# A change to a kernel

A Trainium2 kernel in raw Bass. Each change is traced through the code before it is run; then its result is given, and at the end why.

## The inputs

From the reference program:

~~~python
D_MODEL = 1024
BATCH = 1
SEQ = 256
DEPTH = 2
N_META = 16
DN_HEADS = 4
DN_DK = 128
DN_DV = 128
DN_CONV = 5
DN_CHUNK = 64
DIFF_HEADS = 4
DIFF_D = 64
DIFF_DV = 2 * DIFF_D
MLA_HEADS = 4
MLA_NOPE = 128
MLA_ROPE = 64
MLA_DV = 128
MLA_Q_RANK = 256
MLA_KV_RANK = 128
ROPE_THETA = 10000.0
T5_BUCKETS = 32
T5_MAX_DIST = 128
Q_BLOCK = 128
D_MIX = DN_HEADS * DN_DV + DIFF_HEADS * DIFF_DV + MLA_HEADS * MLA_DV
IN_SPLITS = (
    DN_HEADS * DN_DK,
    DN_HEADS * DN_DK,
    DN_HEADS * DN_DV,
    DN_HEADS * DN_DV,
    2 * DN_HEADS,
    2 * DN_HEADS,
    2 * DIFF_HEADS * DIFF_D,
    2 * DIFF_HEADS * DIFF_D,
    DIFF_HEADS * DIFF_DV,
    MLA_Q_RANK,
    MLA_KV_RANK,
    MLA_ROPE,
)
IN_COLS = 2 * DN_HEADS * DN_DK + 2 * DN_HEADS * DN_DV + 4 * DN_HEADS + 4 * DIFF_HEADS * DIFF_D + DIFF_HEADS * DIFF_DV + MLA_Q_RANK + MLA_KV_RANK + MLA_ROPE
D_FF = 2816
N_EXPERTS = 8
TOP_K = 2
D_FF_EXPERT = 3584
RMS_EPS = 1e-6
~~~

The reference program's inputs, by name, type and shape:

~~~text
x: float32 [1, 256, 1024]
meta_tokens: float32 [16, 1024]
rel_bias_table: float32 [32, 4]
attn_norm_w: float32 [2, 1024]
w_in: float32 [2, 1024, 4048]
dn_conv_w: float32 [2, 5, 1536]
dn_a_log: float32 [2, 2, 4]
dn_dt_bias: float32 [2, 2, 4]
dn_norm_w: float32 [2, 128]
diff_q_norm_w: float32 [2, 64]
diff_k_norm_w: float32 [2, 64]
diff_lambda: float32 [2, 4, 64]
diff_subln_w: float32 [2, 128]
mla_q_lat_norm_w: float32 [2, 256]
mla_w_uq: float32 [2, 256, 768]
mla_kv_lat_norm_w: float32 [2, 128]
mla_w_ukv: float32 [2, 128, 1024]
mla_q_norm_w: float32 [2, 192]
mla_k_norm_w: float32 [2, 192]
w_out: float32 [2, 1536, 1024]
ffn_norm_w: float32 [2, 1024]
ffn_w_gate: float32 [1, 1024, 2816]
ffn_w_up: float32 [1, 1024, 2816]
ffn_w_down: float32 [1, 2816, 1024]
router_w: float32 [1, 1024, 8]
moe_w_gate: float32 [1, 8, 1024, 3584]
moe_w_up: float32 [1, 8, 1024, 3584]
moe_w_down: float32 [1, 8, 3584, 1024]
~~~

## The kernel

This version passes the check below. Parts that the changes do not touch are left out, as marked.

~~~python
import math
from contextlib import ExitStack
import numpy as np
import concourse.bass as bass
from concourse import mybir
F32 = mybir.dt.float32
F32R = mybir.dt.float32r
ALU = mybir.AluOpType
ACT = mybir.ActivationFunctionType
AX = mybir.AxisListType
P = 128
D = 1024
KT = D // P
SEQ = 256
META = 16
T = SEQ + META
DEPTH = 2
H = 4
# ... lines 19 to 21 left out
MR = 64
# ... lines 23 to 28 left out
NEXP = 8
FE = 3584
EPS = 1e-6
BUCKETS = 32
# ... lines 33 to 40 left out
NPAR = 93
M_ID, M_ONE, M_B64, M_B16, M_TRI, M_TRIM = 0, 1, 2, 3, 4, 6
M_LV = 7
# ... lines 44 to 49 stand in the diff
PART = UNIT // 2
SPLITS = 4
def shape_constants():
    j, i = np.meshgrid(np.arange(P), np.arange(P), indexing="ij")
    mats = np.zeros((P, NMAT, P), np.float32)
    mats[:, M_ID] = j == i
    mats[:, M_ONE] = 1
# ... lines 57 to 69 left out
    rot = np.zeros((MR, 2, T), np.float32)
    rot[:, 0] = np.tile(np.cos(ang), (2, 1))
    rot[:, 1] = np.tile(np.sin(ang), (2, 1))
    turn = np.zeros((MR, MR), np.float32)
# ... lines 74 to 88 left out
    onehot = (bucket[None] == np.arange(BUCKETS)[:, None]).astype(np.float32)
# ... lines 90 to 111 left out
class Steps:
    def __init__(self, sem, names):
        self.sem, self.names, self.turn = sem, {n: i + 1 for i, n in enumerate(names)}, -1
        self.order, self.n = list(names), 0
    def begin(self, layer):
        self.turn, self.n = layer, 0
    def mark(self, inst, *name):
        assert self.order[self.n] == name, (self.order[self.n], name)
        self.n += 1
        inst.then_inc(self.sem, 1)
    def wait(self, eng, layer, *name):
        eng.wait_ge(self.sem, layer * len(self.order) + self.names[name])
class Chain:
    def __init__(self, eng, sem):
        self.eng, self.sem, self.n = eng, sem, 0
    def __call__(self, inst):
        self.n += 1
        inst.then_inc(self.sem, 1)
        self.eng.wait_ge(self.sem, self.n)
# ... lines 131 to 203 left out
def program(nc, a, out):
    ctx = ExitStack()
    with ctx:
        def sem(name):
            return ctx.enter_context(nc.semaphore(name))
        at = [((nc.sbuf_base + 63) // 64) * 64]
        def sb(name, shape, dt=F32, offset=None):
            size = int(np.prod(shape[1:])) * 4
            if offset is None:
                offset = at[0]
                at[0] += (size + 31) // 32 * 32
                assert at[0] <= nc.sbuf_usable_end, (name, at[0])
            return nc.alloc_sbuf_tensor_at(name, list(shape), dt, offset=offset)
# ... lines 217 to 222 left out
        u_hi = sb("u_hi", [P, KT, T], F32R)
        u_lo = sb("u_lo", [P, KT, T], F32R)
        mats = sb("mats", [P, NMAT, P])
        rot = sb("rot", [MR, 2, T])
        turn = sb("turn", [MR, MR])
        small = sb("small", [P, 33 + P])
        iota = sb("iota", [P, P])
# ... lines 230 to 236 stand in the diff
        router = sb("router", [P, KT, NEXP])
        crowd = sb("crowd", [P, 1], mybir.dt.int32)
# ... lines 239 to 250 left out
        qkv = put("qkv", [P, 12, T])
# ... lines 252 to 274 left out
        k_tok = put("k_tok", [P, 2, H, P])
        v_tok = put("v_tok", [P, 2, H, P])
        kk = put("kk", [P, 2, H, P])
        qk = put("qk", [P, 2, H, P])
# ... lines 279 to 312 left out
        onehot = put("onehot", [BUCKETS, 544])
        table = put("table", [BUCKETS, H])
        table_b = put("table_b", [BUCKETS, H, P])
        f_rows = put("f_rows", [P, H, 544])
# ... lines 317 to 336 left out
        ye_hi = put("ye_hi", [P, D], F32R)
        ye_f = put("ye_f", [P, D])
# ... lines 339 to 343 left out
        ecol = put("ecol", [P, 2, 2])
        gslot = put("gslot", [P, 1])
# ... lines 346 to 351 stand in the diff
        mla_w_in = sem("mla_w_in")
        router_in = sem("router_in")
        out_sent = sem("out_sent")
        raw_full = [sem(f"raw_full{i}") for i in range(RAW_SLOTS)]
        hi_ready, lo_ready, half_used = sem("hi_ready"), sem("lo_ready"), sem("half_used")
        evac = {"act": sem("evacuated_act"), "dve": sem("evacuated_dve")}
        conv_done, conv_act = sem("conv_done"), sem("conv_act")
        pads_done = sem("pads_done")
        squares_ready, squares_used = sem("squares_ready"), sem("squares_used")
        stat_filled, log_taken, rstd_ready, rstd_used = (sem(x) for x in ("stat_filled", "log_taken", "rstd_ready", "rstd_used"))
        u32_ready, uhi_ready, ulo_ready = sem("u32_ready"), sem("uhi_ready"), sem("ulo_ready")
        hid_ready = sem("hid_ready")
        dve_chain, act_chain = sem("dve_chain"), sem("act_chain")
        init_pe, init_dve = sem("init_pe"), sem("init_dve")
        dn_pe, dn_act, dn_dve = (Steps(sem(f"dn_{e}"), o) for e, o in zip(("pe", "act", "dve"), dn_orders()))
        df, ml = [], []
        for l in range(DEPTH):
            o = attention_orders(len(QUERIES[l]), [("lam",)], [("lam",)], [("lam_p",), ("lam",)])
            df.append([Steps(sem(f"df{l}_{e}"), x) for e, x in zip(("pe", "act", "dve"), o)])
# ... lines 371 to 376 left out
            ml.append([Steps(sem(f"ml{l}_{e}"), x) for e, x in zip(("pe", "act", "dve"), o)])
        fr_pe = Steps(sem("fr_pe"), [("logits",)] + [("u", q) for q in range(4)] + [("h", q) for q in range(4)] + [("rank",)])
        fr_act = Steps(sem("fr_act"), [("u", q) for q in range(4)] + [("h", q) for q in range(4)] + [("gate_exp",)])
        fr_dve = Steps(sem("fr_dve"), [("logits",), ("top",)] + [("u", q) for q in range(4)] + [("mask",), ("slots",)])
        silu_done, eh_ready, turned, et_hi_ready, et_ready = (sem(x) for x in (
            "silu_done", "eh_ready", "turned", "et_hi_ready", "et_ready"))
        sel_ready, gathered, xe_hi_ready, xe_lo_ready, sel_turned, scatter_zeroed = (sem(x) for x in (
            "sel_ready", "gathered", "xe_hi_ready", "xe_lo_ready", "sel_turned", "scatter_zeroed"))
        crowd_ready, moe_done = sem("crowd_ready"), sem("moe_done")
        ecol_ready, gslot_ready = sem("ecol_ready"), sem("gslot_ready")
        sel_t_ready, ye_f_ready, ye_hi_ready, ye_ready, scattered, acc_added = (sem(x) for x in (
# ... lines 388 to 391 left out
        bc = lambda ap, axis, n: ap.unsqueeze(axis).to_broadcast(
            list(ap.shape[:axis]) + [n] + list(ap.shape[axis:]))
        heads = lambda ap: ap.rearrange("p (h n) -> p h n", h=H)
        def level_cols(x, n, odd, hh=None):
# ... lines 396 to 398 left out
        units, groups = [], []
# ... lines 400 to 406 left out
        plan = []
        for l in range(DEPTH):
# ... lines 409 to 422 left out
            if l == 0:
                for g in range(11):
                    for kind, consumer in (("gate", "act"), ("up", "dve")):
                        src = a[f"ffn_w_{kind}"][0, :, 256 * g:256 * g + 256].rearrange("(k p) n -> p k n", p=P)
                        ph[kind].append(group(consumer, [unit(KT, 256, (0, src))]))
                for g in range(4):
                    mem = []
                    for k0, nk in ((0, 8), (8, 7), (15, 7)):
                        src = a["ffn_w_down"][0, k0 * P:(k0 + nk) * P, 256 * g:256 * g + 256].rearrange("(k p) n -> p k n", p=P)
# ... lines 432 to 436 left out
        for u, (_, _, pieces) in enumerate(units):
            arrived[u % RAW_SLOTS] += 16 * len(pieces)
            raw_target.append(arrived[u % RAW_SLOTS])
        def raw_view(u):
            nk, width, _ = units[u]
            return raw[:, u % RAW_SLOTS, 0:nk * width].rearrange("p (k n) -> p k n", k=nk)
        def half(u, i):
            nk, width, _ = units[u]
# ... lines 445 to 447 left out
        def w_view(tiles, u, i):
            n, _, nk, r = half(u, i)
# ... lines 450 to 454 left out
        def moe_stream(sp):
            def load(n, slot, dst_k, src):
                sp.wait_ge(lo_ready, 2 * (n - RAW_SLOTS + 1))
                v = raw[:, slot, :].rearrange("p (k n) -> p k n", k=dst_k)
                sp.dma_start(v, src).then_inc(raw_full[slot], 16)
            def wide(w, e, c, half):
                v = a[w][0].rearrange("e (k p) (c n) -> e c p k n", p=P, n=512)
                return v[e, c, :, 4 * half:4 * half + 4, :]
# ... lines 463 to 483 left out
            sp.wait_ge(crowd_ready, 1)
            with sp.If(sp.value_load(crowd[0:1, 0:1], min_val=0, max_val=1) > 0):
# ... lines 486 to 491 stand in the diff
                v = raw_view(u)
                for c0, src in pieces:
                    sp.dma_start(v[:, :, c0:c0 + src.shape[2]], src).then_inc(raw_full[u % RAW_SLOTS], 16)
            moe_stream(sp)
            sp.wait_ge(moe_done, 1)
            sp.dma_start(out[0].rearrange("(t p) n -> p t n", p=P), acc[:, :, :]).then_inc(out_sent, 16)
# ... lines 498 to 510 stand in the diff
            for hh in range(H):
                skew = bass.AP(scratch.tensor, hh * P * 544 + (T - 1 - SKEW), [[543, P], [1, SKEW_W]])
                pool.dma_start(bias[:, hh, :], skew).then_inc(bias_in, 16)
# ... lines 514 to 519 left out
        def _(act):
            split = [0]
            stat = [0]
            n_u = [0]
            def hi_upto(u):
                while split[0] <= min(u, NU - 1):
                    n = split[0]
                    act.wait_ge(raw_full[n % RAW_SLOTS], raw_target[n])
                    for i in range(2):
                        q, _, _, r = half(n, i)
                        if q >= SPLITS:
                            act.wait_ge(half_used, q - SPLITS + 1)
                        nc.scalar.activation(w_hi[q % SPLITS][:, 0:r.shape[1]], r, ACT.Copy).then_inc(hi_ready, 1)
                    split[0] += 1
            def root(cs, scale, bias_col=61):
# ... lines 535 to 543 stand in the diff
                nc.scalar.activation(lt, lt, ACT.Exp, bias=cols[:, bias_col:bias_col + 1],
                                     scale=-0.5).then_inc(rstd_ready, 1)
            def hi_of_u(c0, src):
                for k in range(KT):
                    n_u[0] += 1
                    act.wait_ge(u32_ready, n_u[0])
                    nc.scalar.activation(u_hi[:, k, c0:T], src[:, k, c0:T], ACT.Copy).then_inc(uhi_ready, 1)
# ... lines 551 to 562 stand in the diff
                for j, g in enumerate(plan[l]["in"]):
                    u = groups[g][1][-1]
                    hi_upto(min(u + 1, groups[plan[l]["in"][-1]][1][-1]))
# ... lines 566 to 583 left out
                    elif j < 14:
                        dst = (dq if j < 12 else dk)[:, 2 * (j % 2):2 * (j % 2) + 2, :]
                        fin = nc.scalar.activation(dst, b, ACT.Copy)
                    else:
                        hf = 256 * (j - 14)
                        for t, (_, m) in enumerate(KEYS):
                            fin = nc.scalar.activation(dv[0:m, t, hf:hf + 256],
                                                       ps[0:m, 2 * (g % 2) + t // 2, 256 * (t % 2):256 * (t % 2) + 256], ACT.Copy)
                    fin.then_inc(evac["act"], 1)
                    if l == 0 and j == 1:
                        act.wait_ge(bias_sent, 16)
# ... lines 595 to 600 stand in the diff
                root(cs, 1.0 / KVRANK)
                for i in range(8):
                    root(cs, 1.0 / 64)
# ... lines 604 to 607 left out
                act.wait_ge(evac["act"], groups[plan[l]["in"][9]][2])
# ... lines 609 to 648 left out
                for name, i in S.order[1:]:
# ... lines 650 to 657 left out
                    else:
                        pe_s.wait(act, 0, "turn", nq * i + nq - 1)
# ... lines 660 to 668 left out
                for k, (_, what, i) in enumerate(S.order[:15]):
# ... lines 670 to 673 left out
                    else:
                        dst = {"qn": mqn, "qr": mqr, "kn": mkn}[what]
# ... lines 676 to 681 left out
                for name, i in S.order[15:]:
# ... lines 683 to 690 left out
                    else:
                        pe_s.wait(act, 0, "turn", nq * i + nq - 1)
# ... lines 693 to 702 left out
                if l == 0:
                    hi_of_u(c0, u32)
                    for j, g in enumerate(plan[l]["gate"]):
# ... lines 706 to 708 left out
                        if j >= 2:
                            act.wait_ge(evac["dve"], groups[plan[l]["up"][j - 2]][2])
# ... lines 711 to 715 left out
            for q in range(8):
                what, t, hf = "uh"[q // 4], q // 2 % 2, q % 2
                fr_pe.wait(act, 0, what, q % 4)
                dst = (x_hi if what == "u" else acc)[:, t, 512 * hf:512 * hf + 512]
# ... lines 720 to 722 left out
            def hi(q0, j, m):
                slot = mslot(j // 2)
                if j % 2 == 0:
                    act.wait_ge(raw_full[slot], arrived[slot] + 16 * (m + 1))
                act.wait_ge(half_used, q0 + j - SPLITS + 1)
                nc.scalar.activation(w_hi[(2 * NU + j) % SPLITS][:, :], raw[:, slot, PART * (j % 2):PART * (j % 2) + PART],
                                     ACT.Copy).then_inc(hi_ready, 1)
# ... lines 730 to 733 left out
            def et_high(item, c, q_down):
                act.wait_ge(turned, 7 * item + c + 1 + 1)
                act.wait_ge(half_used, q_down)
                nc.scalar.activation(et_hi[:, :, :], heads(ps[:, 2, :]), ACT.Copy).then_inc(et_hi_ready, 1)
            def xe_high(g):
                act.wait_ge(gathered, 3 * g + 1)
                nc.scalar.activation(xe_hi[:, :, :].rearrange("p (b k) n -> p b (k n)", b=2), ps[:, 5:7, :],
                                     ACT.Copy).then_inc(xe_hi_ready, 1)
            def chunk(item, c, q):
                for j in range(8, 20):
                    if j == 16:
                        silu(item, c, q + 11)
                        et_high(item, c - 1, q + 8)
                    hi(q, j, 7 * item + c - (j < 12))
            def experts(pas):
                xe_high(pas * (NEXP + 1))
                with act.Fori(0, NEXP) as e:
# ... lines 751 to 761 stand in the diff
                    act.wait_ge(sel_turned, item + 1)
                    nc.scalar.activation(sel_t[:, :, :], ps[:, 5, 0:2 * P].rearrange("p (t n) -> p t n", t=2),
                                         ACT.Copy).then_inc(sel_t_ready, 1)
                    with act.Fori(2, 6) as c:
                        chunk(item, c, q0 + (c - 1) * 12)
# ... lines 767 to 779 left out
                act.wait_ge(ye_f_ready, (pas + 1) * (NEXP + 1))
                nc.scalar.activation(ye_hi[:, :], ye_f[:, :], ACT.Copy).then_inc(ye_hi_ready, 1)
# ... lines 782 to 786 left out
        def _(dve):
# ... lines 788 to 794 left out
            def lo_upto(u):
                while split[0] <= min(u, NU - 1):
                    n = split[0]
                    for i in range(2):
                        q, _, _, r = half(n, i)
                        dve.wait_ge(hi_ready, q + 1)
                        V.tensor_tensor(w_lo[q % SPLITS][:, 0:r.shape[1]], r, w_hi[q % SPLITS][:, 0:r.shape[1]].bitcast(F32),
                                        ALU.subtract).then_inc(lo_ready, 1)
                    split[0] += 1
            used_n = [0]
            def squares(*tiles):
                for i, t in enumerate(tiles):
                    g = len(pieces)
                    if g >= 4:
                        dve.wait_ge(*pieces[g - 4])
                    V.tensor_tensor(sq[0:t.shape[0], g % 4, 0:t.shape[1]], t, t, ALU.mult).then_inc(squares_ready, 1)
                    if i < len(tiles) - 1:
                        used_n[0] += 1
                        pieces.append((squares_used, used_n[0]))
                    else:
                        jobs[0] += 1
                        pieces.append((stat_filled, jobs[0]))
            def factor(cs):
# ... lines 818 to 830 stand in the diff
                r = factor(cs)
                for k in range(KT):
                    V.scalar_tensor_tensor(dst[:, k, cs], h[:, k, cs], par[:, l, col + k:col + k + 1], r,
                                           ALU.mult, ALU.mult).then_inc(u32_ready, 1)
                V.memset(cols[:, 59:60], 0.0).then_inc(rstd_used, 1)
            def model_low(c0, src):
                for k in range(KT):
                    ulo[0] += 1
                    dve.wait_ge(uhi_ready, ulo[0])
                    i = V.tensor_tensor(u_lo[:, k, c0:T], src[:, k, c0:T], u_hi[:, k, c0:T].bitcast(F32), ALU.subtract)
                    i.then_inc(ulo_ready, 1)
            for c, v in ((60, EPS), (61, 0.0), (62, math.log(P ** -0.5)), (63, 1.0)):
                i = V.memset(cols[:, c:c + 1], v)
# ... lines 844 to 869 stand in the diff
                        dve.wait_ge(conv_act, 6 * l + j - 1)
                    for tap in range(TAPS):
                        for t in range(2):
                            w = p_(C_CONV + tap * 12 + 2 * j + t)
                            src = cin[:, j % 2, t, tap:tap + T]
                            dst = cacc[:, j % 2, t, :]
# ... lines 876 to 886 left out
                dve.wait_ge(evac["act"], groups[plan[l]["in"][-1]][2])
                dve.wait_ge(conv_act, 6 * (l + 1))
                def unit_len(i):
                    def go():
                        r = factor(cs)
                        V.tensor_tensor(qkv[:, i, :], qkv[:, i, :], r, ALU.mult).then_inc(rstd_used, 1)
                    return go
                def weighted(parts):
                    def go():
# ... lines 896 to 899 left out
                        i.then_inc(rstd_used, 1)
# ... lines 901 to 933 left out
                V.tensor_scalar(mm_t["T"][:, :], mat(M_TRIM), g_m, None, ALU.mult)
# ... lines 935 to 938 left out
                S.mark(V.tensor_scalar(mm_t["DT"][:, :], ps[:, 7, 0:P], cols[:, 44:45], 0.0, ALU.subtract, ALU.min), "m_diff")
# ... lines 940 to 943 left out
                link(V.tensor_tensor(X["DT"], X["DT"], mat(M_TRIM), ALU.mult))
                V.tensor_tensor(X["PT"], mt[:, 3, :], X["DT"], ALU.mult)
                link(V.tensor_tensor(X["AT"], mt[:, 2, :], X["DT"], ALU.mult))
                link(V.tensor_tensor(X["AT"], X["AT"], ps[:, 7, P:2 * P], ALU.mult))
                V.tensor_scalar(X["Vb"], mt[:, 1, :], b_m, None, ALU.mult)
# ... lines 949 to 958 left out
                        S.mark(V.tensor_tensor(X["T"], ident, ps[:, 1, 0:P], ALU.subtract), "m_T", 0)
# ... lines 960 to 962 left out
                        S.mark(V.tensor_tensor(X["T"], X["T"], ps[:, 3, 0:P], ALU.subtract), "m_T", n)
# ... lines 964 to 970 left out
                for s in range(2):
                    tiles = [s, 1 - s]
                    tok = [slice(META + P * t, META + P * t + P) for t in tiles]
                    B = [{k: v[:, :, :] for k, v in batch[d].items()} for d in range(2)]
                    gd = [gcol[:, tiles[d], 0, 4 * d:4 * d + 4] for d in range(2)]
                    bd = [gcol[:, tiles[d], 1, 4 * d:4 * d + 4] for d in range(2)]
                    for d in range(2):
                        V.tensor_tensor(B[d]["T"], bc(mat(M_TRI + d), 1, H), bc(gd[d], 2, P), ALU.mult)
                        S.mark(V.tensor_tensor(B[d]["TT"], bc(ident, 1, H), bc(bd[d], 2, P), ALU.mult), "rows", s, d)
                    for d in range(2):
# ... lines 981 to 984 left out
                        S.mark(V.tensor_copy(cols[:, c + 8:c + 12], ps[:, b + 2, 4:8]), "cols", s, d)
                        for hh in range(H):
                            i = V.tensor_scalar(B[d]["DT"][:, hh], ps[:, b, P * hh:P * hh + P], cols[:, c + hh:c + hh + 1],
                                                0.0, ALU.subtract, ALU.min)
                        S.mark(i, "diff", s, d)
# ... lines 990 to 1006 stand in the diff
                    for n in range(LEVELS):
                        for d in range(2):
# ... lines 1009 to 1013 left out
                                i = V.tensor_tensor(B[d]["T"], bc(ident, 1, H), heads(ps[:, b, :]), ALU.subtract)
# ... lines 1015 to 1022 left out
                                    "p (c i) -> p c i", i=1 << n), ALU.subtract)
                            S.mark(i, "T", s, n, d)
                            if n < LEVELS - 1:
# ... lines 1026 to 1031 stand in the diff
                        link(V.tensor_tensor(B[d]["T"], heads(ps[:, b + 3, :]), bc(cols[:, c + 12:c + 16], 2, P), ALU.mult))
                        S.mark(V.tensor_tensor(B[d]["Vb"], B[d]["Vb"], B[d]["T"], ALU.add), "r", s, d)
                    for d in range(2):
                        pe_w("out", s, d)
                        src = heads(ps[:, 4 * d + 2, :])
# ... lines 1037 to 1050 left out
                def finish(src, tile, w, cs_, gate):
                    def go():
# ... lines 1053 to 1055 left out
                        i.then_inc(rstd_used, 1)
                        dve.wait_ge(rstd_used, applied[0])
# ... lines 1058 to 1075 left out
                for name, i in S.order[2:]:
# ... lines 1077 to 1088 left out
                    elif name == "probs":
# ... lines 1090 to 1092 left out
                        if i >= 2:
                            pe_s.wait(dve, 0, "turn", i - 2)
# ... lines 1095 to 1115 left out
                def norm_k(hh):
                    def go():
                        r = factor(cs)
                        V.scalar_tensor_tensor(mkn[:, hh, :], mkn[:, hh, :], p_(C_MK), r, ALU.mult, ALU.mult)
                        V.tensor_tensor(mkr[:, hh, :], kr_w[:, :], r[0:MR], ALU.mult).then_inc(rstd_used, 1)
# ... lines 1121 to 1160 left out
                dve.wait_ge(evac["dve"], groups[plan[l]["out"][-1]][2])
                model_norm(l, C_FFN, c0, u32)
                if l == 0:
                    dve.wait_ge(u32_ready, ulo[0] + KT)
                    model_low(c0, u32)
                    for j, g in enumerate(plan[l]["up"]):
                        u = groups[g][1][0]
                        lo_upto(u + 1)
                        dve.wait_ge(evac["act"], groups[plan[l]["gate"][j]][2])
# ... lines 1170 to 1172 left out
                        dve.wait_ge(evac["dve"], groups[g][2])
# ... lines 1174 to 1184 left out
            wide = lambda c: bc(c, 2, NEXP)
# ... lines 1186 to 1224 left out
            def lo(q0, j):
                dve.wait_ge(hi_ready, q0 + j + 1)
                V.tensor_tensor(w_lo[(2 * NU + j) % SPLITS][:, :], raw[:, mslot(j // 2), PART * (j % 2):PART * (j % 2) + PART],
                                w_hi[(2 * NU + j) % SPLITS][:, :].bitcast(F32), ALU.subtract).then_inc(lo_ready, 1)
# ... lines 1229 to 1245 left out
            def xe_low(g, half):
                dve.wait_ge(gathered, 3 * g + 2 + half)
                V.tensor_copy(xe_lo[:, 4 * half:4 * half + 4, :], heads(ps[:, (7, 5)[half], :])).then_inc(xe_lo_ready, 1)
            def outputs(q_end):
                dve.wait_ge(half_used, q_end)
                V.tensor_scalar(ye_f[:, :].rearrange("p (b n) -> p b n", b=2), ps[:, 3:5, :], gslot[:, 0:1], None,
                                ALU.mult).then_inc(ye_f_ready, 1)
            def outputs_low(k):
                dve.wait_ge(ye_hi_ready, k + 1)
                V.tensor_tensor(ye_lo[:, :], ye_f[:, :], ye_hi[:, :].bitcast(F32), ALU.subtract).then_inc(ye_ready, 1)
            def add_scattered(k):
                dve.wait_ge(scattered, k + 1)
                dve.wait_ge(acc_added, k + 1)
                for t in range(2):
                    for hf in range(2):
# ... lines 1261 to 1270 stand in the diff
            def experts(pas):
                g0 = pas * (NEXP + 1)
# ... lines 1273 to 1275 left out
                V.tensor_scalar(sel_t[:, :, :], bc(iota[:, :], 1, 2), 0.0, None, ALU.mult)
# ... lines 1277 to 1287 left out
                xe_low(g0, 0)
                xe_low(g0, 1)
                with dve.Fori(0, NEXP) as e:
# ... lines 1291 to 1306 stand in the diff
                        chunk(item, c, q0 + (c - 1) * 12)
                    q = q0 + 60
                    select(g + 1, pas, e + 1)
                    for j in range(8, 20):
# ... lines 1311 to 1314 left out
                        if j == 18:
                            xe_low(g + 1, 0)
                        lo(q, j)
                    q = q0 + 72
                    hidden(item, 6, q + 3)
# ... lines 1320 to 1328 stand in the diff
                add_scattered(last)
            experts(0)
# ... lines 1331 to 1335 left out
        def _(pe):
            mm = nc.tensor.matmul
            stat = [0]
# ... lines 1339 to 1343 left out
            def sums(rows, which=M_ONE, width=T):
                k = stat[0]
                stat[0] += 1
                if k >= 2:
                    pe.wait_ge(log_taken, k - 1)
# ... lines 1349 to 1354 left out
            def bank_free(g):
                if g >= 2:
                    consumer, _, count = groups[g - 2]
                    pe.wait_ge(evac[consumer], count)
            def stream(g, x, cs, kt0=None):
# ... lines 1360 to 1362 left out
                for ui, u in enumerate(mem):
                    before = sum(units[v][0] for v in mem[:ui])
                    for i in range(2):
                        q, k0, nk, _ = half(u, i)
# ... lines 1367 to 1369 left out
                        for t in range(2):
                            for k in range(nk):
                                ws = slice(P * t, P * t + P)
                                last = three(ps[:, 2 * (g % 2) + t, 0:width], (hi_v[:, k, ws], lo_v[:, k, ws]),
# ... lines 1374 to 1388 stand in the diff
                cs = slice(0, T)
                cso = slice(c0, T)
                qt = QUERIES[l]
                nq = len(qt)
                sums([P] * KT)
# ... lines 1394 to 1399 stand in the diff
                    bank_free(g)
                    u = groups[g][1][0]
                    wv = [(w_view(w_hi, u, i), w_view(w_lo, u, i)) for i in range(2)]
                    pe.wait_ge(lo_ready, 2 * u + 2)
                    for t, (k0, m) in enumerate(KEYS):
                        o = ps[0:m, 2 * (g % 2) + t // 2, 256 * (t % 2):256 * (t % 2) + 256]
                        for k in range(KT):
                            w_h, w_l = wv[k // 4]
                            last = three(o, (u_hi[:, k, k0:k0 + m], u_lo[:, k, k0:k0 + m]), (w_h[:, k % 4, :], w_l[:, k % 4, :]),
# ... lines 1409 to 1414 stand in the diff
                sums([P])
                for i in range(8):
                    sums([P], M_B64)
# ... lines 1418 to 1422 left out
                pe.wait_ge(evac["act"], groups[plan[l]["in"][-1]][2])
                pe.wait_ge(log_taken, stat[0])
# ... lines 1425 to 1432 left out
                for t in range(2):
                    tok = slice(META + P * t, META + P * t + P)
# ... lines 1435 to 1476 left out
                for s in range(2):
                    tiles = [s, 1 - s]
                    tok = [slice(META + P * t, META + P * t + P) for t in tiles]
                    B = [{k: v for k, v in batch[d].items()} for d in range(2)]
# ... lines 1481 to 1608 left out
                for hh in range(H):
                    pe.wait_ge(rstd_used, before + hh + 1)
# ... lines 1611 to 1639 left out
            pe.wait_ge(log_taken, stat[0])
            for t in range(2):
                tok = slice(META + P * t, META + P * t + P)
# ... lines 1643 to 1645 left out
            for q in range(8):
# ... lines 1647 to 1649 left out
                tok = slice(META + P * t, META + P * t + P)
                for k in range(4):
                    src = (u32 if what == "u" else h)[:, 4 * hf + k, tok]
# ... lines 1653 to 1665 left out
            def wide(q0, j0, bank):
                for i in range(4):
                    pe.wait_ge(lo_ready, q0 + j0 + i + 1)
                    wh, wl = pair(j0 + i, 2)
                    for k in range(2):
                        kt = 2 * i + k
                        last = three(ps[:, bank, :], (xe_hi[:, kt, :], xe_lo[:, kt, :]), (wh[:, k, :], wl[:, k, :]),
                                     kt == 0, kt == KT - 1)
                    last.then_inc(half_used, 1)
            def tall(q0, j0, first, last_one):
                for f in range(4):
                    pe.wait_ge(lo_ready, q0 + j0 + f + 1)
                    wh, wl = pair(j0 + f, 1)
                    for b in range(2):
                        cb = slice(512 * b, 512 * b + 512)
                        last = three(ps[:, 3 + b, :], (et_hi[:, f, :], et_lo[:, f, :]), (wh[:, 0, cb], wl[:, 0, cb]),
                                     first and f == 0, last_one and f == 3)
                    last.then_inc(half_used, 1)
            def turn_hidden(item, c):
                pe.wait_ge(eh_ready, 7 * item + c + 1 + 1)
                pe.wait_ge(et_ready, 7 * item + c + 1)
# ... lines 1687 to 1695 stand in the diff
                pe.wait_ge(et_ready, 7 * item + c + 1)
                tall(q, 16, first, False)
            def gather(src, half, bank):
                for k in range(4):
                    for t in range(2):
                        i = mm(ps[:, bank, P * k:P * k + P], src[:, t, P * (4 * half + k):P * (4 * half + k) + P], sel[:, t, :],
# ... lines 1702 to 1719 left out
            def experts(pas):
                g0 = pas * (NEXP + 1)
                if pas:
                    pe.wait_ge(acc_added, g0 + 1)
                gather_most(g0)
                gather_rest(g0)
                with pe.Fori(0, NEXP) as e:
                    item = pas * NEXP + e
                    g = item + pas
                    q0 = 2 * (NU + item * EU)
# ... lines 1730 to 1739 stand in the diff
                        i = mm(ps[:, 6, 0:1], sel[:, t, :].bitcast(F32), ecol[:, 1, t:t + 1], start=(t == 0), stop=(t == 1))
                    i.then_inc(sel_turned, 1)
                    with pe.Fori(2, 6) as c:
                        chunk(item, c, q0 + (c - 1) * 12, False)
# ... lines 1744 to 1780 left out
~~~

## The check

Each version is built for the chip and then run in the instruction-level simulator with its race detector on. The run must end, and the outputs must be finite and agree with the reference within bounds. A version can fail by a data race, a semaphore race, a deadlock, NaN or inf, wrong values, a read of memory that it has not written, or a refusal by the build. The simulator fills memory that was never written with NaN and refuses most reads of bytes that still belong to an earlier tile.

## Change 1, to the kernel above

~~~diff
--- before.py
+++ after.py
@@ -44,6 +44,7 @@
 NMAT = M_LV + 2 * LEVELS
 EXP_LN = "natural_log_exp_and_others"
 RAW_SLOTS = 6
+FACTORS = 3
 FRONT = (2, 3, 6, 7)
 SCATTER = (5, 6, 7, 2)
 UNIT = 2048
@@ -230,7 +231,7 @@
         par = sb("par", [P, DEPTH, NPAR])
         bias = sb("bias", [P, H, SKEW_W])
         sq = sb("sq", [P, 4, T])
-        rstd = sb("rstd", [P, 2, T])
+        rstd = sb("rstd", [P, FACTORS, T])
         lam = sb("lam", [P, 8])
         cols = sb("cols", [P, 64])
         gcol = sb("gcol", [P, 2, 2, 8])
@@ -346,6 +347,7 @@
         assert mark[0] <= u32_at
         ps = ctx.enter_context(nc.psum_tensor("ps", [P, 8, 512], F32))
         scratch = nc.dram_tensor("bias_rows", (H, P, 544), F32, kind="Internal").ap()
+        first_in = sem("first_in")
         consts_in = sem("consts_in")
         h_in = sem("h_in")
         bias_sent, bias_in = sem("bias_sent"), sem("bias_in")
@@ -486,6 +488,8 @@
                 experts(1)
         @block.sync
         def _(sp):
+            sp.dma_start(h[:, :, 0:META], a["meta_t"].rearrange("(k p) n -> p k n", p=P)).then_inc(h_in, 16)
+            sp.dma_start(h[:, :, META:T], a["x_t"].rearrange("(k p) n -> p k n", p=P)).then_inc(h_in, 16)
             for u, (nk, width, pieces) in enumerate(units):
                 if u >= RAW_SLOTS:
                     sp.wait_ge(lo_ready, 2 * (u - RAW_SLOTS + 1))
@@ -498,13 +502,13 @@
             sp.wait_ge(out_sent, 16)
         @block.gpsimd
         def _(pool):
-            for dst, src in ((mats[:, :, :], a["c_mats"]), (rot[:, :, :], a["c_rot"]), (turn[:, :], a["c_turn"]),
+            for dst, src in ((par[:, :, :], a["params"].rearrange("l p n -> p l n")),
+                             (mats[:, 0:M_B64, :], a["c_mats"][:, 0:M_B64, :])):
+                pool.dma_start(dst, src).then_inc(first_in, 16)
+            for dst, src in ((mats[:, M_B64:NMAT, :], a["c_mats"][:, M_B64:NMAT, :]), (rot[:, :, :], a["c_rot"]), (turn[:, :], a["c_turn"]),
                              (small[:, :], a["c_small"]), (iota[:, :], a["c_iota"]),
-                             (par[:, :, :], a["params"].rearrange("l p n -> p l n")),
                              (onehot[:, :], a["c_onehot"]), (table[:, :], a["rel_bias_table"])):
                 pool.dma_start(dst, src).then_inc(consts_in, 16)
-            pool.dma_start(h[:, :, 0:META], a["meta_t"].rearrange("(k p) n -> p k n", p=P)).then_inc(h_in, 16)
-            pool.dma_start(h[:, :, META:T], a["x_t"].rearrange("(k p) n -> p k n", p=P)).then_inc(h_in, 16)
             pool.wait_ge(init_dve, 6)
             pool.dma_start(scratch.rearrange("h p n -> p h n"), f_rows[:, :, :]).then_inc(bias_sent, 16)
             pool.wait_ge(bias_sent, 16)
@@ -535,9 +539,9 @@
                 k = stat[0]
                 stat[0] += 1
                 act.wait_ge(stat_filled, k + 1)
-                if k >= 2:
-                    act.wait_ge(rstd_used, k - 1)
-                lt = rstd[:, k % 2, cs]
+                if k >= FACTORS:
+                    act.wait_ge(rstd_used, k - FACTORS + 1)
+                lt = rstd[:, k % FACTORS, cs]
                 nc.scalar.activation(lt, ps[:, 4 + k % 2, 0:cs.stop - cs.start], ACT.Ln,
                                      bias=cols[:, 60:61], scale=scale).then_inc(log_taken, 1)
                 act.wait_ge(log_taken, k + 1)
@@ -551,12 +555,12 @@
             def conv_silu(l, j):
                 act.wait_ge(conv_done, 6 * l + j + 1)
                 nc.scalar.activation(qkv[:, 2 * j:2 * j + 2, :], cacc[:, j % 2, :, :], ACT.Silu).then_inc(conv_act, 1)
-            act.wait_ge(consts_in, 16 * 8)
             act.wait_ge(init_dve, 1)
             for l in range(DEPTH):
                 c0 = FIRST[l]
                 cs = slice(0, T)
-                hi_upto(groups[plan[l]["in"][1]][1][0])
+                if l:
+                    hi_upto(groups[plan[l]["in"][1]][1][0])
                 nc.scalar.preload_act_table_set(EXP_LN)
                 root(cs, 1.0 / D)
                 hi_of_u(0, u32a)
@@ -595,6 +599,8 @@
                     if 1 <= j <= 6:
                         conv_silu(l, j - 1)
                 nc.scalar.preload_act_table_set(EXP_LN)
+                if l == 0:
+                    act.wait_ge(consts_in, 16 * 6)
                 for i in range(8):
                     root(cs, 1.0, 62 if i < 4 else 61)
                 root(cs, 1.0 / QRANK)
@@ -751,11 +757,10 @@
                     item = pas * NEXP + e
                     g = item + pas
                     q0 = 2 * (NU + item * EU)
-                    for j in range(4):
-                        hi(q0, j, 7 * item)
-                    act.wait_ge(ye_f_ready, g + 1)
-                    nc.scalar.activation(ye_hi[:, :], ye_f[:, :], ACT.Copy).then_inc(ye_hi_ready, 1)
-                    for j in range(4, 8):
+                    for j in range(8):
+                        if j == 4:
+                            act.wait_ge(ye_f_ready, g + 1)
+                            nc.scalar.activation(ye_hi[:, :], ye_f[:, :], ACT.Copy).then_inc(ye_hi_ready, 1)
                         hi(q0, j, 7 * item)
                     silu(item, 0, q0 + 3)
                     chunk(item, 1, q0)
@@ -818,13 +823,13 @@
                 k = applied[0]
                 dve.wait_ge(rstd_ready, k + 1)
                 applied[0] += 1
-                return rstd[:, k % 2, cs]
+                return rstd[:, k % FACTORS, cs]
             def norm_jobs(todo):
-                for i, (tiles, _) in enumerate(todo):
-                    squares(*tiles)
-                    if i:
-                        todo[i - 1][1]()
-                todo[-1][1]()
+                for i in range(len(todo) + 2):
+                    if i < len(todo):
+                        squares(*todo[i][0])
+                    if i >= 2:
+                        todo[i - 2][1]()
             def model_norm(l, col, c0, dst):
                 cs = slice(c0, T)
                 squares(*[h[:, k, cs] for k in range(KT)])
@@ -844,26 +849,30 @@
             i.then_inc(init_dve, 1)
             for c, primed in enumerate((eh_ready, turned, et_ready, acc_added)):
                 V.memset(cols[:, 54 + c:55 + c], 0.0).then_inc(primed, 1)
-            dve.wait_ge(consts_in, 16 * 8)
-            V.tensor_copy(table_b[:, :, :], bc(table[:, :], 2, P)).then_inc(init_dve, 1)
-            for hh in range(H):
-                dve.wait_ge(init_pe, hh + 1)
-                V.tensor_copy(f_rows[:, hh, :].rearrange("p (b n) -> p b n", b=2),
-                              ps[:, 2 * (hh % 2):2 * (hh % 2) + 2, 0:T]).then_inc(init_dve, 1)
             dve.wait_ge(h_in, 32)
+            dve.wait_ge(first_in, 32)
             for l in range(DEPTH):
                 c0 = FIRST[l]
                 cs = slice(0, T)
                 lam_init = 0.8 - 0.6 * math.exp(-0.3 * l)
                 p_ = lambda c, rows=P: par[0:rows, l, c:c + 1]
-                lo_upto(groups[plan[l]["in"][1]][1][0])
                 if l:
+                    lo_upto(groups[plan[l]["in"][1]][1][0])
                     dve.wait_ge(evac["dve"], groups[plan[l - 1]["down"][-1]][2])
                 model_norm(l, C_ATT, 0, u32a)
                 V.memset(cin[:, :, :, 0:2], 0.0)
                 V.memset(cin[:, :, :, 2 + T:4 + T], 0.0).then_inc(pads_done, 1)
                 dve.wait_ge(u32_ready, ulo[0] + KT)
                 model_low(0, u32a)
+                if l == 0:
+                    lo_upto(groups[plan[l]["in"][0]][1][0])
+                    dve.wait_ge(consts_in, 16 * 6)
+                    V.tensor_copy(table_b[:, :, :], bc(table[:, :], 2, P)).then_inc(init_dve, 1)
+                    lo_upto(groups[plan[l]["in"][1]][1][0])
+                    for hh in range(H):
+                        dve.wait_ge(init_pe, hh + 1)
+                        V.tensor_copy(f_rows[:, hh, :].rearrange("p (b n) -> p b n", b=2), ps[:, 4 + 2 * (hh % 2):6 + 2 * (hh % 2), 0:T]
+                                      ).then_inc(init_dve, 1)
                 def conv(j):
                     dve.wait_ge(evac["act"], groups[plan[l]["in"][j]][2])
                     if j >= 2:
@@ -990,17 +999,20 @@
                     for d in range(2):
                         c, b, t = 16 * d, 4 * d, tiles[d]
                         act_w("expcols", s, d)
-                        V.tensor_tensor(B[d]["QE"], qkv[:, 0:4, tok[d]], B[d]["QE"], ALU.mult)
-                        V.tensor_tensor(B[d]["KW"], k_tok[:, t, :, :], bc(cols[:, c + 4:c + 8], 2, P), ALU.mult)
-                        V.tensor_tensor(B[d]["Vb"], v_tok[:, t, :, :], bc(bd[d], 2, P), ALU.mult)
                         link(V.tensor_tensor(B[d]["DT"], B[d]["DT"], bc(mat(M_TRI + d), 1, H), ALU.mult))
-                        V.tensor_tensor(B[d]["PT"], qk[:, t, :, :], B[d]["DT"], ALU.mult)
                         link(V.tensor_tensor(B[d]["AT"], kk[:, t, :, :], B[d]["DT"], ALU.mult))
                         V.scalar_tensor_tensor(cols[:, c + 12:c + 16], bd[d], -1.0, cols[:, c:c + 4], ALU.mult, ALU.mult)
                         S.mark(V.tensor_tensor(B[d]["AT"], B[d]["AT"], heads(ps[:, b + 1, :]), ALU.mult), "prod", s, d)
                     def mask(n, d):
                         S.mark(V.tensor_tensor(B[d]["M"], B[d]["AT"], bc(mat(M_LV + LEVELS * d + n), 1, H), ALU.mult),
                                "mask", s, n, d)
+                    later = []
+                    for d in range(2):
+                        c, t = 16 * d, tiles[d]
+                        later += [(B[d]["Vb"], v_tok[:, t, :, :], bc(bd[d], 2, P)),
+                                  (B[d]["PT"], qk[:, t, :, :], B[d]["DT"]),
+                                  (B[d]["QE"], qkv[:, 0:4, tok[d]], B[d]["QE"]),
+                                  (B[d]["KW"], k_tok[:, t, :, :], bc(cols[:, c + 4:c + 8], 2, P))]
                     for d in range(2):
                         own("prod", s, d)
                         mask(0, d)
@@ -1026,6 +1038,9 @@
                                 if n == 0:
                                     own("T", s, 0, d)
                                 mask(n + 1, d)
+                        if n < 4:
+                            for _ in range(2):
+                                V.tensor_tensor(*later.pop(0), ALU.mult)
                     for d in range(2):
                         c, b = 16 * d, 4 * d
                         pe_w("ks", s, d)
@@ -1261,10 +1276,12 @@
                         part = acc[:, t, 512 * hf:512 * hf + 512]
                         i = V.tensor_tensor(part, part, ps[:, SCATTER[2 * t + hf], :], ALU.add)
                 i.then_inc(acc_added, 1)
-            def chunk(item, c, q):
+            def chunk(item, c, q, scattered_before=None):
                 for j in range(8, 20):
                     if j == 12:
                         hidden(item, c - 1, q + 7)
+                        if scattered_before is not None:
+                            add_scattered(scattered_before)
                     if j == 16:
                         et_low(item, c - 1)
                     lo(q, j)
@@ -1291,16 +1308,13 @@
                     item = pas * NEXP + e
                     g = item + pas
                     q0 = 2 * (NU + item * EU)
-                    for j in range(4):
+                    for j in range(8):
+                        if j == 3:
+                            outputs(q0)
+                        if j == 5:
+                            outputs_low(g)
                         lo(q0, j)
-                    outputs(q0)
-                    lo(q0, 4)
-                    outputs_low(g)
-                    lo(q0, 5)
-                    lo(q0, 6)
-                    add_scattered(g)
-                    lo(q0, 7)
-                    chunk(item, 1, q0)
+                    chunk(item, 1, q0, g)
                     dve.wait_ge(sel_turned, item + 1)
                     V.tensor_copy(gslot[:, :], ps[:, 6, 0:1]).then_inc(gslot_ready, 1)
                     with dve.Fori(2, 6) as c:
@@ -1320,9 +1334,9 @@
                     lo(q, 8)
                     lo(q, 9)
                     lo(q, 10)
-                    xe_low(g + 1, 1)
                     et_low(item, 6)
                     lo(q, 11)
+                    xe_low(g + 1, 1)
                 outputs(2 * (NU + (pas + 1) * NEXP * EU))
                 last = g0 + NEXP
                 outputs_low(last)
@@ -1374,15 +1388,16 @@
                                              (x[0][:, k0 + k, cs], x[1][:, k0 + k, cs]),
                                              k0 + k == 0, ui == len(mem) - 1 and i == 1 and k == nk - 1)
                         last.then_inc(half_used, 1)
-            pe.wait_ge(consts_in, 16 * 8)
-            pe.wait_ge(init_dve, 2)
-            for hh in range(H):
-                if hh >= 2:
-                    pe.wait_ge(init_dve, hh + 1)
-                for b in range(2):
-                    i = mm(ps[:, 2 * (hh % 2) + b, 0:T], table_b[:, hh, :], onehot[:, T * b:T * b + T], start=True, stop=True)
-                i.then_inc(init_pe, 1)
-            pe.wait_ge(init_dve, 6)
+            def bias_rows():
+                pe.wait_ge(log_taken, stat[0])
+                pe.wait_ge(init_dve, 2)
+                for hh in range(H):
+                    if hh >= 2:
+                        pe.wait_ge(init_dve, hh + 1)
+                    for b in range(2):
+                        i = mm(ps[:, 4 + 2 * (hh % 2) + b, 0:T], table_b[:, hh, :], onehot[:, T * b:T * b + T], start=True, stop=True)
+                    i.then_inc(init_pe, 1)
+            pe.wait_ge(first_in, 32)
             n_u = [0]
             for l in range(DEPTH):
                 c0 = FIRST[l]
@@ -1394,6 +1409,8 @@
                 n_u[0] += KT
                 pe.wait_ge(ulo_ready, n_u[0])
                 for j, g in enumerate(plan[l]["in"]):
+                    if l == 0 and j == 1:
+                        bias_rows()
                     if j < 14:
                         stream(g, (u_hi, u_lo), cs)
                         continue
@@ -1409,6 +1426,9 @@
                                          k == 0, k == KT - 1)
                             if t == 2 and k % 4 == 3:
                                 last.then_inc(half_used, 1)
+                if l == 0:
+                    pe.wait_ge(consts_in, 16 * 6)
+                    pe.wait_ge(init_dve, 6)
                 for i in range(8):
                     sums([P])
                 sums([P, P])
@@ -1687,9 +1707,11 @@
                 for f in range(4):
                     i = nc.tensor.transpose(ps[:, 2, P * f:P * f + P], eh[:, P * f:P * f + P], ident)
                 i.then_inc(turned, 1)
-            def chunk(item, c, q, first):
+            def chunk(item, c, q, first, added=None):
                 pe.wait_ge(silu_done, 7 * item + c)
                 wide(q, 8, 0)
+                if added is not None:
+                    pe.wait_ge(acc_added, added + 1)
                 turn_hidden(item, c - 1)
                 pe.wait_ge(eh_ready, 7 * item + c + 1)
                 wide(q, 12, 1)
@@ -1730,10 +1752,9 @@
                     pe.wait_ge(xe_hi_ready, g + 1)
                     pe.wait_ge(xe_lo_ready, 2 * g + 2)
                     wide(q0, 0, 0)
+                    wide(q0, 4, 1)
                     scatter(g)
-                    wide(q0, 4, 1)
-                    pe.wait_ge(acc_added, g + 1 + 1)
-                    chunk(item, 1, q0, True)
+                    chunk(item, 1, q0, True, g + 1)
                     for t in range(2):
                         nc.tensor.transpose(ps[:, 5, P * t:P * t + P], sel[:, t, :].bitcast(F32), ident)
                     for t in range(2):
~~~

### Trace

1. The hunks, in the diff's order.
- `FACTORS = 3`, and `rstd` goes from `[P, 2, T]` to `[P, 3, T]`: SBUF, 1088 bytes more per partition.
- New semaphore `first_in`.
- The two `h` loads move from the gpsimd queue to the head of the sync queue and still increment `h_in`.
- The gpsimd constant loads split: `par` and `mats[:, 0:2]` on `first_in`, the rest on `consts_in`.
- `root` takes slot `k % FACTORS` and waits on `rstd_used`.
- ScalarE loses its initial `consts_in` wait and its first `hi_upto` at l = 0, and waits for `16 * 6` later.
- The ScalarE expert start becomes one loop over j with `ye_hi` at j = 4.
- VectorE: `factor`, `norm_jobs` two jobs deep, the bias rows inside layer 0 on banks 4 to 7, products deferred in `later`, and `add_scattered`, `outputs`, `outputs_low` and `xe_low` moved.
- TensorE: `bias_rows()` before j = 1, new waits on `first_in` and `consts_in`, `wide(q0, 4, 1)` before `scatter`, and the `acc_added` wait inside `chunk`.

2. Space. The growth is 1088 bytes and the total cannot be formed from the printed lines, so no sum is made.

3. `h` loads. Sync issues two with `.then_inc(h_in, 16)`, total 32. VectorE keeps `dve.wait_ge(h_in, 32)` before `model_norm`. The target equals the total, so every increment must arrive. Closed.

4. `first_in`. Two loads give 32. VectorE and TensorE both wait for 32. `M_ID, M_ONE, M_B64` are 0, 1, 2, so the slice holds identity and ones. The first `sums([P] * KT)` uses `M_ONE`, and `model_norm` reads `par`. Both are covered. The bias columns of the first `root` come from `cols`, and ScalarE keeps `act.wait_ge(init_dve, 1)`. Closed.

5. `consts_in`. The old tuple was mats, rot, turn, small, iota, par, onehot, table: eight loads, and the waits said `16 * 8`. The new tuple, counted out:
 (1) `mats[:, M_B64:NMAT, :]`, (2) `rot`, (3) `turn`, (4) `small`, (5) `iota`, (6) `onehot`, (7) `table`.
Only `par` left the list. The `mats` entry was split and one part stayed, so seven loads remain, each with `.then_inc(consts_in, 16)`: a total of 112. The three new waits all say `consts_in, 16 * 6`, which is 96.

6. Can 96 stand for a known set of loads? All seven are issued back to back by `pool` with no wait between them. The Trainium skill's DMA page says a SWDGE load posts +1 from each of 16 engines, that these engines finish independently, that completion is not FIFO per issuing engine, and that loads in flight sharing one semaphore can fill each other's count. So 96 can be met by loads 1 to 6 complete, by 2 to 7 complete with the large `mats` load still moving, or by mixtures of partial counts. The wait is met by different increments on different schedules.

7. What follows the wait? On VectorE: `dve.wait_ge(consts_in, 16 * 6)` then `V.tensor_copy(table_b[:, :, :], bc(table[:, :], 2, P))`. `table` is the seventh load, so even if loads finished in issue order, 96 would leave it unproved. On TensorE, `bias_rows` reads `onehot`, guarded only through `init_dve` 2, which rests on the same 96. TensorE's own wait before the `M_B64` sums is also 96. No printed wait reaches 112. The ambiguous semaphore wait comes ahead of the unordered reads.

8. Do the bias rows otherwise hold? `init_dve` goes 1 (`cols`), 2 (`table_b`), 3 to 6 (`f_rows`). TensorE at hh = 2 waits for 3, at hh = 3 for 4. Banks for hh = 0, 1, 2, 3 are 4-5, 6-7, 4-5, 6-7. The model norm's sum used bank 4, and `pe.wait_ge(log_taken, stat[0])` covers its read. Streams g = 0 and 1 use banks 0 to 3, so they are apart. TensorE waits for `init_dve` 6 before the next sums. Closed.

9. Deadlock at layer 0? ScalarE after `hi_of_u` runs `hi_upto(u + 1)` at j = 0. VectorE does `lo_upto` for group 0, the table copy, then group 1, which that `hi_upto` has split. With four split slots, halves 0 to 3 need no `half_used`. ScalarE's `bias_sent` wait is at j = 1, and TensorE runs `bias_rows` before streaming j = 1. No cycle.

10. `rstd` depth. Job 3 waits for `rstd_used` 1, job 4 for 2. `norm_jobs` at i = 2 runs `squares` for job 2, then applies job 0; at i = 3 it issues job 3's squares, then applies job 1. Job 3's root needs job 0 applied, which precedes. TensorE's statistics bank needs `log_taken` k - 1, and job k - 2's logarithm needs only `rstd_used` k - 4. With one job the range is 3 and the apply comes at i = 2. Closed.

11. `later`. It has eight entries and two are popped at each n from 0 to 3, so all are issued by n = 3. `NMAT = M_LV + 2 * LEVELS`, but the value of `LEVELS` is left out. `DT` was linked before the `PT` product. `Vb` is next read by VectorE in "r", after the levels. TensorE's readers of `QE`, `KW` and `PT` are left out, so that placement is only consistent as far as printed.

12. Experts. At j = 3 `outputs(q0)` waits for earlier halves only. ScalarE has done hi 0 to 3 and `ye_hi` before hi 4, and VectorE's `outputs_low` sits before lo 5, so the waits advance. TensorE runs `wide(q0, 4, 1)` on bank 1, then `scatter` on 5, 6, 7, 2. In chunk 1, `wide(q, 8, 0)` uses bank 0 and needs lo 8 to 11, issued before VectorE's j = 12. `hidden` waits for half q0 + 7, which `wide(q0, 4, 1)` gives before scatter. TensorE then waits for `acc_added` g + 2 before `turn_hidden` writes bank 2. The old target was the same g + 2. Closed.

13. `xe_low(g + 1, 1)` now follows `et_low(item, 6)` and `lo(q, 11)`. TensorE's tail that meets it is left out, and no printed line makes it wait on that copy earlier.

14. Weighing. The certain fault is the count: seven loads, 112 increments, waits for 96. It is met in layer 0 before the bias rows, on every schedule. Its first form is a wait that different increments can satisfy, with the unordered read of `table` (a data race) directly behind it. Values might even come out right if the loads land early. The forecast is a semaphore race, with a data race as the near alternative.

Verdict before the run: it fails with a semaphore race (chance of passing: 4 in 100).

### Result

The version failed with a semaphore race.

~~~text
SemaphoreRace: DVE (I-2841) waits for semaphore $101 consts_in >= 96, which can be met by Pool (I-626) (incremented it to 16), Pool (I-627) (incremented it to 32), Pool (I-628) (incremented it to 48), Pool (I-629) (incremented it to 64), Pool (I-630) (incremented it to 80), Pool (I-631) (incremented it to 96) and also by Pool (I-627) (incremented it to 32), Pool (I-628) (incremented it to 48), Pool (I-629) (incremented it to 64), Pool (I-630) (incremented it to 80), Pool (I-631) (incremented it to 96), Pool (I-632) (incremented it to 112): on hardware the wait may pass after either.
~~~

## Trying a fix

Steps 5 to 7 found this fault: in the message, I-626 to I-631 are loads 1 to 6 and I-632 is `table`, bringing `consts_in` to 112. The fix is for VectorE, ScalarE and TensorE each to wait for all seven, `16 * 7`.

~~~diff
--- before.py
+++ after.py
@@ -601,5 +601,5 @@
                 nc.scalar.preload_act_table_set(EXP_LN)
                 if l == 0:
-                    act.wait_ge(consts_in, 16 * 6)
+                    act.wait_ge(consts_in, 16 * 7)
                 for i in range(8):
                     root(cs, 1.0, 62 if i < 4 else 61)
@@ -867,5 +867,5 @@
                 if l == 0:
                     lo_upto(groups[plan[l]["in"][0]][1][0])
-                    dve.wait_ge(consts_in, 16 * 6)
+                    dve.wait_ge(consts_in, 16 * 7)
                     V.tensor_copy(table_b[:, :, :], bc(table[:, :], 2, P)).then_inc(init_dve, 1)
                     lo_upto(groups[plan[l]["in"][1]][1][0])
@@ -1428,5 +1428,5 @@
                                 last.then_inc(half_used, 1)
                 if l == 0:
-                    pe.wait_ge(consts_in, 16 * 6)
+                    pe.wait_ge(consts_in, 16 * 7)
                     pe.wait_ge(init_dve, 6)
                 for i in range(8):
~~~

Seven loads give 112, and a wait for the whole total can be met in one way only, so `table`, `onehot` and the matrices are all present behind it. No new wait on another engine arises, since the pool queue issues all seven before its first wait. The remaining risk is a hidden second fault: the readers of the products in `later`, the space total and the expert tail rest on left-out lines. Passing is likely. Chance of passing: 86 in 100.

The patched version passed the check.

The run confirms that `16 * 7` at the three waits cures the fault in the simulator's check; the patched version was not run on a chip. Since the seven loads share one semaphore, the copy from `table` also waits for the `mats` load, which it does not read.

## Why change 1 failed

The rule that decides the case: where loads that share a semaphore may all be in flight when a wait is met, and are not ordered among themselves, the wait proves a particular load only when it asks for their whole total. It comes from the message, and the Trainium skill's DMA page agrees. Before the change eight loads met waits for `16 * 8`.

A chip could be harmed: at 96 `table`, `onehot` or the masks in `mats` may not have landed, and if it is `table`, `table_b` would be built from stale bytes. No run measured how often.

The trace in hindsight. The forecast before the first run was right. Step 5 decided it by its count, and step 6 named the same two sets that the message prints; both hold. The result settles which of the two forms in step 14 is reported. Step 11 rested partly on left-out readers of `QE`, `KW` and `PT`, and step 13 on TensorE's left-out tail; the pass of the patched version, which keeps those lines, supports both in the simulator only. Step 12 closed the place of `add_scattered` at j = 12, and the patched version keeps it there and passes, though no run tested that placement alone.

To carry over. When loads that share a semaphore are split or moved to another one, recount the entries left in the list and compare every wait with their total. Unless increments that the engine is already ordered behind meet the wait, a smaller count is sound only where each increment that it leaves out is ordered after the wait or after the increments that it counts; these seven loads have no such order, so VectorE's wait, which has nothing ahead of it that covers them, needs the full total.
